# A change to a kernel

A Trainium2 kernel in Tile. Each change is traced through the code before it is run; then its result is given, and at the end why.

## The inputs

From the reference program:

~~~python
D_MODEL = 1024
BATCH = 1
SEQ = 512
DEPTH = 1
GDN_HEADS = 8
GDN_DK = 128
GDN_DV = 128
GDN_CONV = 4
GDN_CHUNK = 64
DSA_HEADS = 8
DSA_KV_HEADS = 2
DSA_DH = 128
IDX_HEADS = 8
IDX_DIM = 64
TOPK_MAX = 256
Q_BLOCK = 128
D_FF = 2816
FFN_CONV = 3
EPS = 1e-6
GDN_QK_W = GDN_HEADS * GDN_DK
GDN_V_W = GDN_HEADS * GDN_DV
GDN_CONV_CH = 2 * GDN_QK_W + GDN_V_W
DSA_Q_W = DSA_HEADS * DSA_DH
DSA_KV_W = DSA_KV_HEADS * DSA_DH
IDX_Q_W = IDX_HEADS * IDX_DIM
IN_SPLITS = (GDN_CONV_CH, GDN_V_W, GDN_HEADS, GDN_HEADS,
             DSA_Q_W, DSA_KV_W, DSA_KV_W, IDX_Q_W, IDX_DIM, IDX_HEADS,
             D_MODEL, D_MODEL)
N_IN = GDN_CONV_CH + GDN_V_W + 2 * GDN_HEADS + DSA_Q_W + 2 * DSA_KV_W + IDX_Q_W + IDX_DIM + IDX_HEADS + 2 * D_MODEL
kernel_name = "hybrid_gdn_dsa_convglu_block"
_drawn_inputs = setup_inputs
def setup_inputs(seed: int = 0) -> dict:
    key = jax.random.key(seed)
    ks = jax.random.split(key, 16)
    f32 = jnp.float32
    def nrm(k, shape, scale):
        return jax.random.normal(k, shape, f32) * scale
    x = nrm(ks[0], (BATCH, SEQ, D_MODEL), 1.0)
    norm1_g = 1.0 + nrm(ks[1], (DEPTH, D_MODEL), 0.02)
    w_in = nrm(ks[2], (DEPTH, D_MODEL, N_IN), D_MODEL ** -0.5)
    gdn_conv_w = nrm(ks[3], (DEPTH, GDN_CONV, GDN_CONV_CH), GDN_CONV ** -0.5)
    gdn_a_log = jnp.log(jax.random.uniform(ks[4], (DEPTH, GDN_HEADS), f32, 1.0, 16.0))
    dt = jnp.exp(jax.random.uniform(ks[5], (DEPTH, GDN_HEADS), f32, math.log(1e-3), math.log(1e-1)))
    gdn_dt_bias = dt + jnp.log(-jnp.expm1(-dt))
    gdn_norm_g = 1.0 + nrm(ks[6], (DEPTH, GDN_DV), 0.02)
    idx_k_norm_g = 1.0 + nrm(ks[7], (DEPTH, IDX_DIM), 0.02)
    branch_gate_b = nrm(ks[8], (DEPTH, 2 * D_MODEL), 0.02)
    w_out = nrm(ks[9], (DEPTH, D_MODEL, D_MODEL), D_MODEL ** -0.5)
    norm2_g = 1.0 + nrm(ks[10], (DEPTH, D_MODEL), 0.02)
    ffn_w_up = nrm(ks[11], (DEPTH, D_MODEL, 2 * D_FF), D_MODEL ** -0.5)
    ffn_conv_w = nrm(ks[12], (DEPTH, FFN_CONV, 2 * D_FF), FFN_CONV ** -0.5)
    ffn_conv_b = nrm(ks[13], (DEPTH, 2 * D_FF), 0.02)
    ffn_w_down = nrm(ks[14], (DEPTH, D_FF, D_MODEL), D_FF ** -0.5)
    final_g = 1.0 + nrm(ks[15], (D_MODEL,), 0.02)
    return {"x": x, "norm1_g": norm1_g, "w_in": w_in, "gdn_conv_w": gdn_conv_w,
            "gdn_a_log": gdn_a_log, "gdn_dt_bias": gdn_dt_bias, "gdn_norm_g": gdn_norm_g,
            "idx_k_norm_g": idx_k_norm_g, "branch_gate_b": branch_gate_b, "w_out": w_out,
            "norm2_g": norm2_g, "ffn_w_up": ffn_w_up, "ffn_conv_w": ffn_conv_w,
            "ffn_conv_b": ffn_conv_b, "ffn_w_down": ffn_w_down, "final_g": final_g}
def setup_inputs(seed=0):
    import zlib
    import numpy as np
    out = dict(_drawn_inputs(seed))
    spreads = {}
    factors = {'norm1_g': 3.31,
     'gdn_norm_g': 8.0,
     'idx_k_norm_g': 6.686,
     'branch_gate_b': 8.0,
     'norm2_g': 11.738,
     'ffn_conv_b': 11.428,
     'final_g': 8.203}
    for name, (base, spread) in spreads.items():
        noise = np.random.default_rng([zlib.crc32(name.encode()), seed]).standard_normal(out[name].shape)
        drawn = base * np.exp(spread * noise) if base else spread * noise
        out[name] = __import__('jax').numpy.asarray(drawn.astype(out[name].dtype))
    for name, factor in factors.items():
        out[name] = (out[name] * factor).astype(out[name].dtype)
    return out
~~~

## The kernel

This version passes the check below.

~~~python
import numpy as np
from contextlib import ExitStack
import concourse.bass as bass
import concourse.tile as tile
from concourse import mybir
from concourse._compat import with_exitstack
from concourse.masks import make_identity
F = mybir.dt.float32
R = mybir.dt.float32r
I32 = mybir.dt.int32
AF = mybir.ActivationFunctionType
OP = mybir.AluOpType
AX = mybir.AxisListType
PSUM = bass.MemoryType.PSUM
DRAM = bass.MemoryType.DRAM
D = 1024
S = 512
NT = S // 128
KT = D // 128
H = 8
HH = 4
DK = 128
IDXD = 64
TOPK = 128
FF = 2816
NF = FF // 128
EPS = 1e-6
NEG = -1e30
TAKEN = -3e38
_QKV, _Z, _A, _B, _DQ, _DKV, _DV, _IQ, _IK, _IW, _GA, _GB = (
    0, 3072, 4096, 4104, 4112, 5136, 5392, 5648, 6160, 6224, 6232, 7256)
_GATES = [("z", 0), ("z", 1), ("ga", 0), ("ga", 1), ("gb", 0), ("gb", 1), ("gb", 2), ("gb", 3),
          ("z", 2), ("z", 3), ("ga", 2), ("ga", 3)]
def _in_chunks():
    t = []
    t.append(("dv", [_DV, _DV + 128]))
    t.append(("small", None))
    t += [("iq", [_IQ + 256 * j, _IQ + 256 * j + 128]) for j in range(2)]
    gdn = [[("gdn", [_QKV + 1024 * part + 512 * hh + 256 * j + 128 * i for i in range(2)])
            for part in (1, 0, 2) for j in range(2)] for hh in range(2)]
    dsa = [("dk", [_DKV, _DKV + 128])]
    dsa += [("dq", [_DQ + 256 * j, _DQ + 256 * j + 128]) for j in range(4)]
    t += gdn[0] + dsa + gdn[1]
    off = {"z": _Z, "ga": _GA, "gb": _GB}
    t += [(k, [off[k] + 256 * j, off[k] + 256 * j + 128]) for k, j in _GATES]
    return t
def _pack_weights(w_in, w_out, w_up, w_down):
    out = []
    def chunk(w, starts):
        c = np.concatenate([w[:, s:s + 128] for s in starts], axis=1)
        c = c.reshape(2, 4, 128, 256).transpose(0, 2, 1, 3).reshape(2, 128, 1024)
        out.extend([c[0], c[1]])
    for kind, starts in _in_chunks():
        if kind == "small":
            c = np.zeros((D, 128), w_in.dtype)
            c[:, 0:64] = w_in[:, _IK:_IK + 64]
            c[:, 64:80] = w_in[:, _A:_A + 16]
            c[:, 80:88] = w_in[:, _IW:_IW + 8]
            out.append(c.reshape(8, 128, 128).transpose(1, 0, 2).reshape(128, 1024))
        else:
            chunk(w_in, starts)
    for j in range(4):
        chunk(w_out, [256 * j, 256 * j + 128])
    for f in range(NF):
        chunk(w_up, [128 * f, FF + 128 * f])
    for half in range(2):
        c = w_down[:, 512 * half:512 * half + 512].reshape(NF // 2, 2, 128, 512)
        out.extend(c.transpose(0, 2, 1, 3).reshape(NF // 2, 128, 1024))
    return np.ascontiguousarray(np.stack(out))
DUMP = None
@with_exitstack
def hybrid_block(ctx: ExitStack, tc: tile.TileContext, x: bass.AP, wp: bass.AP, chan: bass.AP,
                 rows: bass.AP, out: bass.AP):
    nc = tc.nc
    V, A, P, T = nc.vector, nc.scalar, nc.gpsimd, nc.tensor
    def dump(name, ap):
        if DUMP is not None:
            DUMP(nc, name, ap)
    const = ctx.enter_context(tc.tile_pool(name="const", bufs=1))
    psum = ctx.enter_context(tc.tile_pool(name="psum", bufs=1, space=PSUM))
    dram = ctx.enter_context(tc.tile_pool(name="dram", bufs=1, space=DRAM))
    def acc(name="acc"):
        return psum.tile([128, 512], F, name=name, tag="acc", bufs=3)
    def tp(name="tp"):
        return psum.tile([128, 512], F, name=name, tag="tp", bufs=2)
    def ptb(name="pT"):
        return psum.tile([128, 512], F, name=name, tag="pT", bufs=1)
    def rec(name="rec"):
        return psum.tile([128, 512], F, name=name, tag="rec", bufs=2)
    def bcast(row0, n, parts=128):
        return bass.AP(tensor=rows.tensor, offset=rows.offset + row0, ap=[[0, parts], [1, n]])
    ident = const.tile([128, 128], F, name="ident")
    make_identity(nc, ident)
    ones = const.tile([128, 128], F, name="ones")
    V.memset(ones, 1.0)
    triu = const.tile([128, 128], F, name="triu")
    P.affine_select(out=triu, in_=ones, pattern=[[1, 128]], base=0, channel_multiplier=-1,
                    compare_op=OP.is_ge, fill=0.0)
    ch = const.tile([128, 288], F, name="ch")
    rv = const.tile([128, 208], F, name="rv")
    fw = ch[:, 96:228].rearrange("p (t w) -> p t w", w=3)
    fb = ch[:, 228:272]
    g1, g2n = ch[:, 272:280], ch[:, 280:288]
    warm = const.tile([128, 1], F, name="warm")
    A.activation(warm, ones[:, 0:1], AF.Sqrt)
    def after(ins, before):
        tc.add_manual_dep(ins.ins, before.ins.name,
                          mybir.DependencyInfo(mybir.DependencyClass.NoSync, mybir.DependencyReason.DATA),
                          reason="order")
        return ins
    def rsqrt(y, v, tmp, it):
        V.tensor_scalar(it, v.bitcast(I32), -0.5, 1597463007.0, op0=OP.mult, op1=OP.add)
        cur = it.bitcast(F)
        for _ in range(3):
            V.scalar_tensor_tensor(tmp, cur, -0.5, cur, op0=OP.mult, op1=OP.mult)
            V.tensor_mul(tmp, tmp, v)
            V.scalar_tensor_tensor(y, tmp, 1.5, cur, op0=OP.add, op1=OP.mult)
            cur = y
    def rsqrt_of(v, n, name):
        sc = const.tile([128, 3, n], F, name=name + "_sc", tag="rsc%d" % n, bufs=2)
        it = const.tile([128, n], I32, name=name + "_it", tag="rit%d" % n, bufs=2)
        rsqrt(sc[:, 0], v, sc[:, 1], it)
        return sc[:, 0]
    eps = const.tile([128, 1], F, name="eps")
    V.memset(eps, EPS)
    neps = const.tile([128, 1], F, name="neps")
    V.memset(neps, -0.5 * EPS)
    def part_of(ss, name, bufs, part=(eps, neps), eng=V):
        p = const.tile([128, 2], F, name=name, bufs=bufs)
        eng.tensor_scalar(p[:, 0:1], ss, 1.0 / D, part[0], op0=OP.mult, op1=OP.add)
        eng.tensor_scalar(p[:, 1:2], ss, -0.5 / D, part[1], op0=OP.mult, op1=OP.add)
        return p[:, 0:1], p[:, 1:2]
    def rms_of(ss, part=(eps, neps)):
        w = const.tile([128, 5], F, name="rms", bufs=4)
        nv = w[:, 0:1]
        root = A.activation(w[:, 1:2], ss, AF.Sqrt, scale=1.0 / D, bias=part[0])
        V.tensor_scalar(nv, ss, -0.5 / D, part[1], op0=OP.mult, op1=OP.add)
        V.reciprocal(w[:, 2:3], w[:, 1:2])
        V.tensor_scalar(w[:, 3:4], w[:, 2:3], w[:, 2:3], nv, op0=OP.mult, op1=OP.mult)
        V.tensor_scalar(w[:, 4:5], w[:, 3:4], 1.5, w[:, 2:3], op0=OP.add, op1=OP.mult)
        return w[:, 4:5], root
    def load_sqrt(after):
        A.activation(warm, after, AF.Sqrt, scale=0.0, bias=ones[:, 0:1])
    pipe = ctx.enter_context(tc.tile_pool(name="pipe", bufs=1))
    pos = [0]
    def load():
        raw = pipe.tile([128, 1024], F, name="raw", bufs=3)
        nc.sync.dma_start(raw, wp[pos[0]])
        pos[0] += 1
        hi = pipe.tile([128, 1024], R, name="whi", bufs=3)
        lo = pipe.tile([128, 1024], R, name="wlo", bufs=3)
        return raw, hi, lo
    def piece(lo_engine):
        raw, hi, lo = load()
        A.copy(hi, raw)
        lo_engine.tensor_sub(lo, raw, hi.bitcast(F))
        return hi, lo
    def passes(o, lhs, rhs, first, last, shared=False):
        (lh, ll), (rh, rl) = lhs, rhs
        a = T.matmul(o, lh, rl, start=first, stop=False, skip_group_check=shared)
        T.matmul(o, ll, rh, start=False, stop=False, skip_group_check=shared)
        return a, T.matmul(o, lh, rh, start=False, stop=last, skip_group_check=shared)
    def cols(pc, k, n, c0, c1):
        return tuple(w.rearrange("p (k c) -> p k c", c=n)[:, k, c0:c1] for w in pc)
    uTh = const.tile([128, KT, S], R, name="uTh", tag="uTh")
    uTl = const.tile([128, KT, S], R, name="uTl", tag="uTl")
    def transpose_split(src, g, th, tl, tb, pool, tag):
        for q in range(2):
            p = tp("xT")
            for k in range(4):
                T.transpose(p[:, 128 * k:128 * k + 128], src[:, 512 * q + 128 * k:512 * q + 128 * k + 128],
                            ident)
            ug = pool.tile([128, 512], F, name="ug", **tag)
            uv = ug.rearrange("p (k t) -> p k t", t=128)
            V.tensor_mul(uv, p.rearrange("p (k t) -> p k t", t=128),
                         g[:, 4 * q:4 * q + 4].unsqueeze(2).to_broadcast([128, 4, 128]))
            o = (slice(None), slice(4 * q, 4 * q + 4), slice(128 * tb, 128 * tb + 128))
            A.copy(th[o], uv)
            (V, P)[q].tensor_sub(tl[o], uv, th[o].bitcast(F))
    wz = psum.tile([128, 512], F, name="wz", tag="rec", bufs=2)
    for i in range(24):
        T.transpose(wz[:, 0:128], ident, ident)
    st1 = tc.alloc_tile_pool(name="st1", bufs=1, reuse_waits="tile")
    xt = [st1.tile([128, D], F, name="xt", bufs=4) for _ in range(NT)]
    uv0 = st1.tile([128, KT, 128], F, name="uv0")
    def load_x(tb):
        nc.sync.dma_start(xt[tb], x[128 * tb:128 * tb + 128])
    for q in range(2):
        nc.sync.dma_start(xt[0][:, 512 * q:512 * q + 512], x[0:128, 512 * q:512 * q + 512])
    load_x(1)
    nc.sync.dma_start(ch, chan)
    dvp = [load(), load()]
    load_x(2)
    sp = load()
    load_x(3)
    nc.sync.dma_start(rv, bcast(5120, 208))
    dps = [acc().rearrange("p (t c) -> p t c", c=256) for _ in range(2)]
    sacc = acc()
    def norm(tb):
        xn = st1.tile([128, D], F, name="xn", bufs=2)
        ss = const.tile([128, 2], F, name="ss1", bufs=2)
        if tb > 0:
            A.activation(xn, xt[tb], AF.Square, accum_out=ss[:, 0:1])
            r, root = rms_of(ss[:, 0:1])
            V.tensor_scalar(xn[:, 0:512], xt[tb][:, 0:512], r, None, op0=OP.mult)
            A.activation(xn[:, 512:], xt[tb][:, 512:], AF.Identity, scale=r)
            transpose_split(xn, g1, uTh, uTl, tb, st1, {"bufs": 3})
            return root
        A.activation(xn[:, 0:512], xt[tb][:, 0:512], AF.Square, accum_out=ss[:, 0:1])
        part = part_of(ss[:, 0:1], "sp1", 1)
        V.scalar_tensor_tensor(xn[:, 512:], xt[tb][:, 512:], 1.0, xt[tb][:, 512:], op0=OP.mult,
                               op1=OP.mult, accum_out=ss[:, 1:2])
        r, root = rms_of(ss[:, 1:2], part)
        for qs in (slice(0, 256), slice(256, 512), slice(512, 1024)):
            v = V.tensor_scalar(xn[:, qs], xt[tb][:, qs], r, None, op0=OP.mult)
        for q in range(2):
            p = tp("xT")
            for k in range(4):
                T.transpose(p[:, 128 * k:128 * k + 128],
                            xn[:, 512 * q + 128 * k:512 * q + 128 * k + 128], ident)
            for k in range(0, 4, 2):
                kk = 4 * q + k
                v = after(V.tensor_mul(
                    uv0[:, kk:kk + 2], p[:, 128 * k:128 * k + 256].rearrange("p (k t) -> p k t", t=128),
                    g1[:, kk:kk + 2].unsqueeze(2).to_broadcast([128, 2, 128])), v)
    def split(raw, hi, lo):
        for eng, c in ((V, slice(0, 512)), (P, slice(512, 1024))):
            A.copy(hi[:, c], raw[:, c])
            eng.tensor_sub(lo[:, c], raw[:, c], hi[:, c].bitcast(F))
    def dv_mm(tb):
        for kk in range(KT):
            raw, *pc = dvp[kk // 4]
            o = dps[tb // 2][:, tb % 2]
            if tb == 0:
                T.matmul(o, uv0[:, kk], cols([raw], kk % 4, 256, 0, 256)[0], start=kk == 0,
                         stop=kk == KT - 1, skip_group_check=True)
            else:
                t = slice(128 * tb, 128 * tb + 128)
                passes(o, (uTh[:, kk, t], uTl[:, kk, t]), cols(pc, kk % 4, 256, 0, 256),
                       kk == 0 and tb % 2 == 0, kk == KT - 1, shared=True)
    def small_mm(q):
        t = slice(256 * q, 256 * q + 256)
        for k in range(KT):
            passes(sacc[:, t], cols(sp[1:], k, 128, 0, 128), (uTh[:, k, t], uTl[:, k, t]), k == 0, k == KT - 1)
    norm(0)
    root = norm(1)
    for p in dvp:
        split(*p)
    A.copy(uTh[:, :, 0:128], uv0)
    P.tensor_sub(uTl[:, :, 0:128], uv0, uTh[:, :, 0:128].bitcast(F))
    dv_mm(0)
    root = norm(2)
    split(*sp)
    dv_mm(1)
    root = norm(3)
    small_mm(0)
    dv_mm(2)
    dv_mm(3)
    small_mm(1)
    st1.release()
    cw = const.tile([128, 24, 4], F, name="cw")
    P.tensor_scalar(cw, ch[:, 0:96].rearrange("p (t w) -> p t w", w=4), 0.5, None, op0=OP.mult)
    dtb, alog = rv[:, 0:8], rv[:, 8:16]
    ikg = rv[:, 144:208]
    gng = const.tile([128, 128], F, name="gng")
    P.tensor_scalar(gng, rv[:, 16:144], 0.5, None, op0=OP.mult)
    def u_blk(k, tb):
        return uTh[:, k, 128 * tb:128 * tb + 128], uTl[:, k, 128 * tb:128 * tb + 128]
    def token_major(eng):
        pcs = [piece(eng), piece(eng)]
        ps = [acc().rearrange("p (t c) -> p t c", c=256) for _ in range(2)]
        for i in range(2):
            for tb in range(NT):
                for k in range(4):
                    kk = 4 * i + k
                    passes(ps[tb // 2][:, tb % 2], u_blk(kk, tb), cols(pcs[i], k, 256, 0, 256),
                           kk == 0 and tb % 2 == 0, kk == KT - 1, shared=True)
        return ps
    def channel_major(eng):
        pcs = [piece(eng), piece(V)]
        ps = [acc(), acc()]
        for i, pc in enumerate(pcs):
            for t in range(2):
                for k in range(4):
                    kk = 4 * i + k
                    passes(ps[t], cols(pc, k, 256, 128 * t, 128 * t + 128), (uTh[:, kk], uTl[:, kk]),
                           kk == 0, kk == KT - 1)
        return ps
    PR = tc.alloc_tile_pool(name="PR", bufs=1, side="right", reuse_waits="tile")
    PL = tc.alloc_tile_pool(name="PL", bufs=1, reuse_waits="tile")
    def half_kb(name):
        return PR.tile([128, 512], F, name=name, tag="dqo", bufs=9)
    mask = PR.tile([128, 1280], F, name="mask")
    m_off = [0, 128, 384, 768]
    dv = PR.tile([128, NT, 256], F, name="dv", tag="k4", bufs=2)
    for j, p in enumerate(dps):
        A.copy(dv[:, 2 * j:2 * j + 2], p)
    smT = PR.tile([128, 512], F, name="smT", tag="y", bufs=2)
    A.copy(smT, sacc)
    smp = tp("smp")
    for tb in range(NT):
        T.transpose(smp[:, 128 * tb:128 * tb + 128], smT[:, 128 * tb:128 * tb + 128], ident)
    sm = PR.tile([128, NT, 128], F, name="sm", tag="t", bufs=3)
    V.tensor_copy(sm, smp.rearrange("p (t c) -> p t c", c=128))
    def red(o, i, op=OP.add):
        V.tensor_reduce(o, i, axis=AX.X, op=op)
    ikn = PR.tile([128, NT, 2, IDXD], F, name="ikn", tag="t", bufs=3)
    st = const.tile([128, 4, NT], F, name="lnst")
    red(st[:, 0], sm[:, :, 0:64])
    V.tensor_scalar(st[:, 0], st[:, 0], 1.0 / IDXD, None, op0=OP.mult)
    V.tensor_sub(ikn[:, :, 0], sm[:, :, 0:64], st[:, 0].unsqueeze(2).to_broadcast([128, NT, IDXD]))
    V.tensor_mul(ikn[:, :, 1], ikn[:, :, 0], ikn[:, :, 0])
    red(st[:, 1], ikn[:, :, 1])
    V.tensor_scalar(st[:, 1], st[:, 1], 1.0 / IDXD, EPS, op0=OP.mult, op1=OP.add)
    r = rsqrt_of(st[:, 1], NT, "rik")
    for tb in range(NT):
        V.scalar_tensor_tensor(ikn[:, tb, 0], ikn[:, tb, 0], r[:, tb:tb + 1], ikg, op0=OP.mult, op1=OP.mult)
    V.tensor_copy(ikn[:, :, 1], ikn[:, :, 0])
    ikp = tp("ikp")
    for tb in range(NT):
        T.transpose(ikp[:, 128 * tb:128 * tb + 128], ikn[:, tb].rearrange("p a c -> p (a c)"), ident)
    ikh = PR.tile([128, 512], R, name="ikh", tag="ik", bufs=2)
    ikl = PR.tile([128, 512], R, name="ikl", tag="ik", bufs=2)
    A.copy(ikh, ikp)
    V.tensor_sub(ikl, ikp, ikh.bitcast(F))
    iw = const.tile([128, NT, 8], F, name="iw")
    V.tensor_scalar(iw, sm[:, :, 80:88], float((H ** -0.5) * (IDXD ** -0.5)), None, op0=OP.mult)
    def sc8(name):
        return const.tile([128, NT, H], F, name=name)
    def b8(ap):
        return ap.unsqueeze(1).to_broadcast([128, NT, H])
    beta, gd, G, GL, eG, neG, kde, dl = (sc8(n) for n in ("beta", "gd", "G", "GL", "eG", "neG", "kde", "dl"))
    s0, s1, s2 = sc8("s0"), sc8("s1"), sc8("s2")
    A.activation(beta, sm[:, :, 72:80], AF.Tanh, scale=0.5)
    V.tensor_scalar(beta, beta, 0.5, 0.5, op0=OP.mult, op1=OP.add)
    na = const.tile([128, H], F, name="na")
    after(A.activation(na, alog, AF.Exp), root)
    V.tensor_scalar(na, na, -1.0, None, op0=OP.mult)
    V.tensor_add(s0, sm[:, :, 64:72], b8(dtb))
    V.scalar_tensor_tensor(s1, s0, -1.0, s0, op0=OP.mult, op1=OP.min)
    A.activation(s1, s1, AF.Exp)
    V.tensor_scalar(s2, s1, 2.0, None, op0=OP.add)
    V.reciprocal(s2, s2)
    V.tensor_mul(s1, s1, s2)
    V.tensor_mul(s2, s1, s1)
    V.tensor_scalar(gd, s2, 1.0 / 17, 1.0 / 15, op0=OP.mult, op1=OP.add)
    for c in (13, 11, 9, 7, 5, 3, 1):
        V.tensor_mul(gd, gd, s2)
        V.tensor_scalar(gd, gd, 1.0 / c, None, op0=OP.add)
    V.tensor_mul(gd, gd, s1)
    V.tensor_scalar(s0, s0, 0.0, None, op0=OP.max)
    V.scalar_tensor_tensor(gd, gd, 2.0, s0, op0=OP.mult, op1=OP.add)
    V.tensor_mul(gd, gd, b8(na))
    gp = tp("gp")
    g2 = gd.rearrange("p t h -> p (t h)")
    T.matmul(gp[:, 0:32], triu, g2, start=True, stop=True)
    T.matmul(gp[:, 32:64], ones, g2, start=True, stop=True)
    V.tensor_copy(G, gp[:, 0:32].rearrange("p (t h) -> p t h", h=H))
    V.tensor_copy(GL, gp[:, 32:64].rearrange("p (t h) -> p t h", h=H))
    A.activation(eG, G, AF.Exp)
    V.tensor_scalar(neG, eG, -1.0, None, op0=OP.mult)
    A.activation(dl, GL, AF.Exp)
    V.tensor_sub(kde, GL, G)
    A.activation(kde, kde, AF.Exp)
    nG = sc8("nG")
    V.tensor_scalar(nG, G, -1.0, None, op0=OP.mult)
    gt = tp("gt")
    T.transpose(gt[0:32, 0:128], G.rearrange("p t h -> p (t h)"), ident)
    gts = const.tile([32, 128], F, name="gts")
    V.tensor_copy(gts, gt[0:32, 0:128])
    gdr = dram.tile([32, 128], F, name="gdr")
    A.dma_start(gdr, gts)
    iq = []
    for j in range(2):
        for t, p in enumerate(channel_major(P)):
            for s in range(2):
                q = PR.tile([128, 512], R, name="iq", tag="dqo", bufs=9)
                src = p[64 * s:64 * s + 64]
                A.copy(q[0:64], src)
                V.tensor_sub(q[64:128], src, q[0:64].bitcast(F))
                iq.append(q)
    score = {}
    for b in range(1, NT):
        n = 128 * (b + 1)
        score[b] = mask[:, m_off[b]:m_off[b] + n]
        for h in range(H):
            p = tp("rel")[:, :n]
            T.matmul(p, iq[h][:, 128 * b:128 * b + 128], ikh[:, :n], start=True, stop=False)
            T.matmul(p, iq[h][:, 128 * b:128 * b + 128], ikl[:, :n], start=False, stop=True)
            w = iw[:, b, h:h + 1]
            rl = PR.tile([128, 512], F, name="rl", tag="p", bufs=4)[:, :n]
            A.activation(rl, p, AF.Relu)
            if h == 0:
                V.tensor_scalar(score[b], rl, w, 0.0, op0=OP.mult, op1=OP.add)
            else:
                V.scalar_tensor_tensor(score[b], rl, w, score[b], op0=OP.mult, op1=OP.add)
        P.affine_select(out=score[b][:, n - 128:], in_=score[b][:, n - 128:], pattern=[[-1, 128]], base=0,
                        channel_multiplier=1, compare_op=OP.is_ge, fill=NEG)
    def conv_silu(p, ti, dst=None):
        y = PR.tile([128, 512], F, name="y", bufs=2)
        t = PR.tile([128, 512], F, name="t", bufs=3)
        with tc.high_priority():
            A.copy(t, p)
        V.tensor_scalar(y, t, cw[:, ti, 3:4], None, op0=OP.mult)
        for s in range(1, 4):
            V.scalar_tensor_tensor(y[:, s:], t[:, :512 - s], cw[:, ti, 3 - s:4 - s], y[:, s:],
                                   op0=OP.mult, op1=OP.add)
        A.activation(t, y, AF.Tanh)
        dst = t if dst is None else dst
        V.scalar_tensor_tensor(dst, t, 1.0, y, op0=OP.add, op1=OP.mult)
        return dst
    oA = []
    rqs = []
    def gdn_half(hh):
        hs = slice(HH * hh, HH * hh + HH)
        kT = PL.tile([128, HH, 512], F, name="kT", bufs=2)
        qT = PL.tile([128, HH, 512], F, name="qT")
        kt = PL.tile([128, NT, HH, 128], F, name="kt")
        vt = PL.tile([128, NT, HH, 128], F, name="vt")
        MT = PL.tile([128, NT, HH, 128], F, name="MT")
        at = PR.tile([128, NT, HH, 128], F, name="at", bufs=2)
        def sc(name, n=1):
            return const.tile([128, n, NT, HH], F, name=name, bufs=2)
        ssk, ssq = sc("ssk"), sc("ssq")
        sqj = PL.tile([128, 128], F, name="sqj", bufs=1)
        def sumsq(src, dst, keep):
            for c in range(NT):
                p = rec("kqt")
                for h in range(HH):
                    T.transpose(p[:, 128 * h:128 * h + 128], src[:, h, 128 * c:128 * c + 128], ident)
                for h in range(HH):
                    A.activation(sqj, p[:, 128 * h:128 * h + 128], AF.Square, accum_out=dst[:, 0, c, h:h + 1])
                if keep is not None:
                    V.tensor_copy(keep[:, c], p.rearrange("p (h d) -> p h d", d=128))
        for j in range(2):
            for t, p in enumerate(channel_major(P)):
                conv_silu(p, 8 + HH * hh + 2 * j + t, kT[:, 2 * j + t])
        sumsq(kT, ssk, kt)
        V.tensor_scalar(ssk, ssk, EPS, None, op0=OP.add)
        rk0 = rsqrt_of(ssk.rearrange("p o t h -> p (o t h)"), 16, "rk").rearrange("p (t h) -> p t h", h=HH)
        ks = sc("ks", 5)
        rk, mk, nk, bk, kd = (ks[:, i] for i in range(5))
        V.tensor_copy(rk, rk0)
        V.tensor_mul(bk, rk, beta[:, :, hs])
        V.tensor_mul(mk, bk, rk)
        V.tensor_mul(nk, rk, ssk[:, 0])
        V.tensor_mul(kd, rk, kde[:, :, hs])
        for j in range(2):
            for t, p in enumerate(channel_major(P)):
                conv_silu(p, HH * hh + 2 * j + t, qT[:, 2 * j + t])
        sumsq(qT, ssq, None)
        V.tensor_scalar(ssq, ssq, EPS, None, op0=OP.add)
        rq = sc("rq")
        rq0 = rsqrt_of(ssq.rearrange("p o t h -> p (o t h)"), 16, "rq")
        V.tensor_scalar(rq.rearrange("p o t h -> p (o t h)"), rq0, float(DK ** -0.5), None, op0=OP.mult)
        for c in range(NT):
            ge = PL.tile([128, 2, HH, 128], F, name="ge", tag="g4", bufs=2)
            r0 = c * H + HH * hh
            A.dma_start(ge[:, 0], bass.AP(tensor=gdr.tensor, offset=gdr.offset + r0 * 128,
                                          ap=[[0, 128], [128, HH], [1, 128]]))
            P.affine_select(out=ge[:, 1], in_=ge[:, 0], pattern=[[0, HH], [1, 128]], base=0,
                            channel_multiplier=-1, compare_op=OP.is_ge, fill=NEG)
            for h in range(HH):
                A.activation(ge[:, 1, h], ge[:, 1, h], AF.Exp, bias=nG[:, c, HH * hh + h:HH * hh + h + 1])
            A.activation(ge[:, 0], ge[:, 0], AF.Exp)
            cs = slice(128 * c, 128 * c + 128)
            for h2 in range(2):
                p = rec("kk").rearrange("p (h a i) -> p h a i", h=2, a=2)
                for i in range(2):
                    h = 2 * h2 + i
                    T.matmul(p[:, i, 0], kT[:, h, cs], kT[:, h, cs], start=True, stop=True)
                    T.matmul(p[:, i, 1], kT[:, h, cs], qT[:, h, cs], start=True, stop=True)
                for i in range(2):
                    h = 2 * h2 + i
                    V.scalar_tensor_tensor(MT[:, c, h], p[:, i, 0], mk[:, c, h:h + 1], ge[:, 1, h],
                                           op0=OP.mult, op1=OP.mult)
                    V.scalar_tensor_tensor(at[:, c, h], p[:, i, 1], rk[:, c, h:h + 1], ge[:, 1, h],
                                           op0=OP.mult, op1=OP.mult)
            P.tensor_mul(qT[:, :, cs], qT[:, :, cs], ge[:, 0])
            for h in range(HH):
                A.activation(kt[:, c, h], kt[:, c, h], AF.Identity, scale=kd[:, c, h:h + 1])
        for j in range(2):
            for t, p in enumerate(channel_major(P)):
                h = 2 * j + t
                vT = conv_silu(p, 16 + HH * hh + h)
                pv = rec("vt").rearrange("p (c d) -> p c d", d=128)
                for c in range(NT):
                    T.transpose(pv[:, c], vT[:, 128 * c:128 * c + 128], ident)
                for c in range(NT):
                    A.activation(vt[:, c, h], pv[:, c], AF.Identity, scale=nk[:, c, h:h + 1])
        bl = dram.tile([64, 1024], F, name="bl%d" % hh)
        def blk(b):
            return bass.AP(tensor=bl.tensor, offset=bl.offset + 1024 * b,
                           ap=[[32, 32], [4096, 16], [1, 32]])
        MTf = MT.rearrange("p c h i -> p (c h) i")
        for b in range(4):
            A.dma_start(blk(b), MTf[32 * b:32 * b + 32, :, 32 * b:32 * b + 32])
        nn = PL.tile([64, 32, 32], F, name="nn", tag="g4", bufs=2)
        A.dma_start(nn, bl.rearrange("p (j i) -> p j i", i=32))
        wi = PL.tile([64, 32, 32], F, name="wi", tag="g4", bufs=2)
        tw = PL.tile([64, 256], F, name="tw")
        V.tensor_scalar(wi, nn, -1.0, None, op0=OP.mult)
        V.memset(wi.rearrange("p j i -> p (j i)")[:, 0:1024:33], 1.0)
        for j in range(1, 31):
            m = 31 - j
            w = tw[:, :j * m].rearrange("p (r i) -> p r i", i=m)
            V.tensor_mul(w, wi[:, 0:j, j:j + 1].to_broadcast([64, j, m]),
                         nn[:, j:j + 1, j + 1:].to_broadcast([64, j, m]))
            V.tensor_sub(wi[:, 0:j, j + 1:], wi[:, 0:j, j + 1:], w)
        A.dma_start(bl.rearrange("p (j i) -> p j i", i=32), wi)
        for b in range(4):
            A.dma_start(MTf[32 * b:32 * b + 32, :, 32 * b:32 * b + 32], blk(b))
        UT = PL.tile([128, 16, 64], F, name="UT", tag="g4", bufs=2)
        V.memset(UT[0:32, :, 32:64], 0.0)
        for b in range(3):
            V.transpose(UT[32 * b:32 * b + 32, :, 32 * (b % 2):32 * (b % 2) + 32],
                        MTf[32 * b:32 * b + 32, :, 32 * b:32 * b + 32])
        yt = PL.tile([128, 16, 32], F, name="yt", tag="St")
        p1 = rec("m1").rearrange("p (n i) -> p n i", i=32)
        for n in range(16):
            for a in (0, 64):
                T.matmul(p1[a + 32:a + 64, n], MTf[a:a + 32, n, a + 32:a + 64], UT[a:a + 32, n, 0:32],
                         start=True, stop=True)
        for a in (32, 96):
            V.tensor_copy(yt[a:a + 32], p1[a:a + 32])
        p2 = rec("m2").rearrange("p (n i) -> p n i", i=32)
        for n in range(16):
            for a in (0, 64):
                T.matmul(p2[a:a + 32, n], yt[a + 32:a + 64, n], MTf[a + 32:a + 64, n, a + 32:a + 64],
                         start=True, stop=True)
            T.matmul(p2[32:64, n], MTf[32:64, n, 32:64], yt[32:64, n], start=True, stop=True)
        for a in (0, 64):
            V.tensor_scalar(MTf[a:a + 32, :, a + 32:a + 64], p2[a:a + 32], -1.0, None, op0=OP.mult)
        V.tensor_scalar(UT[32:64, :, 0:32], p2[32:64], -1.0, None, op0=OP.mult)
        y2 = PL.tile([128, 16, 64], F, name="y2", tag="g4", bufs=2)
        for q in range(2):
            p3 = rec("m3").rearrange("p (n i) -> p n i", i=64)
            for n in range(8):
                T.matmul(p3[64:128, n], MTf[0:64, 8 * q + n, 64:128], UT[0:64, 8 * q + n], start=True, stop=True)
            A.copy(y2[64:128, 8 * q:8 * q + 8], p3[64:128])
        for q in range(2):
            p4 = rec("m4").rearrange("p (n i) -> p n i", i=64)
            for n in range(8):
                T.matmul(p4[0:64, n], y2[64:128, 8 * q + n], MTf[64:128, 8 * q + n, 64:128], start=True, stop=True)
            V.tensor_scalar(MTf[0:64, 8 * q:8 * q + 8, 64:128], p4[0:64], -1.0, None, op0=OP.mult)
        St = PL.tile([128, HH, 128], F, name="St", tag="St")
        for c in range(NT):
            cs = slice(128 * c, 128 * c + 128)
            g = HH * hh
            if c:
                ps = rec("kS").rearrange("p (h d) -> p h d", d=128)
                for h in range(HH):
                    T.matmul(ps[:, h], kT[:, h, cs], St[:, h], start=True, stop=True)
                for h in range(HH):
                    V.scalar_tensor_tensor(vt[:, c, h], ps[:, h], neG[:, c, g + h:g + h + 1], vt[:, c, h],
                                           op0=OP.mult, op1=OP.add)
            ps = rec("TR").rearrange("p (h d) -> p h d", d=128)
            for h in range(HH):
                T.matmul(ps[:, h], MT[:, c, h], vt[:, c, h], start=True, stop=True)
            for h in range(HH):
                A.activation(vt[:, c, h], ps[:, h], AF.Identity, scale=bk[:, c, h:h + 1])
            po = rec("o").rearrange("p (h d) -> p h d", d=128)
            if c + 1 < NT:
                pu = rec("upd").rearrange("p (h d) -> p h d", d=128)
                for h in range(HH):
                    T.matmul(pu[:, h], kt[:, c, h], vt[:, c, h], start=True, stop=True)
            for h in range(HH):
                if c:
                    T.matmul(po[:, h], qT[:, h, cs], St[:, h], start=True, stop=False)
                T.matmul(po[:, h], at[:, c, h], vt[:, c, h], start=not c, stop=True)
            if c + 1 < NT:
                if c:
                    for h in range(HH):
                        V.scalar_tensor_tensor(St[:, h], St[:, h], dl[:, c, g + h:g + h + 1], pu[:, h],
                                               op0=OP.mult, op1=OP.add)
                else:
                    V.tensor_copy(St, pu)
            A.copy(at[:, c], po)
        so = sc("so")
        for c in range(NT):
            for h in range(HH):
                A.activation(sqj, at[:, c, h], AF.Square, scale=rq[:, 0, c, h:h + 1],
                             accum_out=so[:, 0, c, h:h + 1])
        sof = so.rearrange("p o t h -> p (o t h)")
        V.tensor_scalar(sof, sof, 1.0 / DK, EPS, op0=OP.mult, op1=OP.add)
        f = sc("f")
        V.tensor_mul(f.rearrange("p o t h -> p (o t h)"), rsqrt_of(sof, 16, "ro"),
                     rq.rearrange("p o t h -> p (o t h)"))
        for c in range(NT):
            for h in range(HH):
                V.scalar_tensor_tensor(at[:, c, h], at[:, c, h], f[:, 0, c, h:h + 1], gng,
                                       op0=OP.mult, op1=OP.mult)
        dump("oA%d" % hh, at)
        oA.append(at)
    gdn_half(0)
    V.memset(mask[:, 0:128], 0.0)
    P.affine_select(out=mask[:, 0:128], in_=mask[:, 0:128], pattern=[[-1, 128]], base=0,
                    channel_multiplier=1, compare_op=OP.is_ge, fill=NEG)
    for b in range(1, NT):
        n = 128 * (b + 1)
        top = const.tile([128, 8], F, name="top", bufs=2)
        for i in range(TOPK // 8):
            V.max(top, score[b])
            V.match_replace(score[b], top, score[b], TAKEN)
        V.tensor_scalar(score[b], score[b], -2e38, NEG, op0=OP.is_gt, op1=OP.mult)
    dk = PR.tile([128, 2, 512], F, name="dk", tag="k4", bufs=2)
    for t, p in enumerate(channel_major(P)):
        A.copy(dk[:, t], p)
    dq = []
    for j in range(4):
        for t, p in enumerate(channel_major(P)):
            q = half_kb("dq")
            A.copy(q, p)
            dq.append(q)
    gdn_half(1)
    oB = []
    sd = float(DK ** -0.5)
    def attend_a(h, b):
        n = 128 * (b + 1)
        pl = tp("lg")
        T.matmul(pl[:, :n], dq[h][:, 128 * b:128 * b + 128], dk[:, h // 4, :n], start=True, stop=True)
        pe = PR.tile([128, 512], F, name="pe", tag="p", bufs=4)[:, :n]
        rs = const.tile([128, 3], F, name="rs", bufs=3)
        V.tensor_add(pe, pl[:, :n], mask[:, m_off[b]:m_off[b] + n])
        red(rs[:, 0:1], pe, OP.max)
        V.tensor_scalar(rs[:, 0:1], rs[:, 0:1], -sd, None, op0=OP.mult)
        A.activation(pe, pe, AF.Exp, scale=sd, bias=rs[:, 0:1], accum_out=rs[:, 1:2])
        V.reciprocal(rs[:, 2:3], rs[:, 1:2])
        return pl[:, 0:128], pe, rs
    def attend_b(h, b, po, pe, rs):
        n = 128 * (b + 1)
        pt = ptb()[:, :n]
        for k in range(b + 1):
            T.transpose(pt[:, 128 * k:128 * k + 128], pe[:, 128 * k:128 * k + 128], ident)
        pT = PR.tile([128, 512], F, name="pT", tag="ik", bufs=2)[:, :n]
        A.copy(pT, pt)
        for k in range(b + 1):
            T.matmul(po, pT[:, 128 * k:128 * k + 128], dv[:, k, 128 * (h // 4):128 * (h // 4) + 128],
                     start=k == 0, stop=k == b)
        if b == 0:
            oB.append(half_kb("oB").rearrange("p (b d) -> p b d", d=128))
        A.activation(oB[h][:, b], po, AF.Identity, scale=rs[:, 2:3])
    items = [(h, b) for h in range(H) for b in range(NT)]
    st = attend_a(*items[0])
    for i, it in enumerate(items):
        nxt = attend_a(*items[i + 1]) if i + 1 < len(items) else None
        attend_b(*it, *st)
        st = nxt
    PL.release()
    FL = tc.alloc_tile_pool(name="FL", bufs=1, reuse_waits="tile")
    h_t = FL.tile([128, NT, D], F, name="h")
    for tb in range(NT):
        nc.sync.dma_start(h_t[:, tb], x[128 * tb:128 * tb + 128])
    def big(pool, name):
        return pool.tile([128, 2, 512], R, name=name, tag="big", bufs=8 if pool is FL else 14)
    mix = [[big(FL, "mix") for _ in range(2)] for _ in range(4)]
    def gate_bias(off):
        gb = PR.tile([128, 256], F, name="gbias", bufs=2)
        A.dma_start(gb, bcast(2048 + off, 256))
        return gb.unsqueeze(1).to_broadcast([128, 2, 256])
    def tmp(name):
        return PR.tile([128, 512], F, name=name, tag="t", bufs=3).rearrange("p (t c) -> p t c", c=256)
    def gated(o, p, bias):
        t = tmp("tg")
        V.tensor_add(t, p, bias)
        A.activation(t, t, AF.Tanh, scale=0.5)
        V.scalar_tensor_tensor(o, t, 1.0, o, op0=OP.add, op1=OP.mult)
    def z_chunk(j):
        for t2, p in enumerate(token_major(P)):
            t = tmp("tz")
            A.activation(t, p, AF.Tanh, scale=0.5)
            V.scalar_tensor_tensor(t, t, 1.0, p, op0=OP.add, op1=OP.mult)
            o = oAv[j][:, 2 * t2:2 * t2 + 2]
            P.tensor_mul(o, o, t)
    def ga_chunk(j):
        bias = gate_bias(256 * j)
        for t2, p in enumerate(token_major(P)):
            gated(oAv[j][:, 2 * t2:2 * t2 + 2], p, bias)
    def gb_chunk(j):
        bias = gate_bias(1024 + 256 * j)
        for t2, p in enumerate(token_major(P)):
            tb = slice(2 * t2, 2 * t2 + 2)
            t = tmp("tg")
            V.tensor_add(t, p, bias)
            A.activation(t, t, AF.Tanh, scale=0.5)
            for i in range(2):
                o = oB[2 * j + i][:, tb]
                V.scalar_tensor_tensor(o, t[:, :, 128 * i:128 * i + 128], 1.0, o, op0=OP.add, op1=OP.mult)
    def mix_chunk(j):
        for t2 in range(2):
            tb = slice(2 * t2, 2 * t2 + 2)
            pm = tp("mixT").rearrange("p (i t d) -> p i t d", i=2, t=2)
            for i in range(2):
                o = oB[2 * j + i][:, tb]
                V.tensor_add(o, o, oAv[j][:, tb, 128 * i:128 * i + 128])
                for t in range(2):
                    T.transpose(pm[:, i, t], o[:, t], ident)
            ts = slice(256 * t2, 256 * t2 + 256)
            pmv = pm.rearrange("p i t d -> p i (t d)")
            A.copy(mix[j][0][:, :, ts], pmv)
            V.tensor_sub(mix[j][1][:, :, ts], pmv, mix[j][0][:, :, ts].bitcast(F))
    oAv = [oA[j // 2].rearrange("p t h d -> p t (h d)")[:, :, 256 * (j % 2):256 * (j % 2) + 256] for j in range(4)]
    for kind, j in _GATES:
        {"z": z_chunk, "ga": ga_chunk, "gb": gb_chunk}[kind](j)
        if kind == "gb" and j < 2:
            mix_chunk(j)
        if kind == "ga" and j >= 2:
            mix_chunk(j)
    hTh = const.tile([128, KT, S], R, name="hTh", tag="uTh")
    hTl = const.tile([128, KT, S], R, name="hTl", tag="uTl")
    g2b = [half_kb("g2b") for _ in range(2)]
    for q in range(2):
        nc.sync.dma_start(g2b[q], bcast(1024 + 512 * q, 512))
    ss2 = const.tile([128, NT, 4], F, name="ss2")
    load_sqrt(oAv[3][:, 3, 255:256])
    sp2, hns, hg = [], [], []
    mark = done = None
    def channels(tb, hn, order=None):
        nonlocal mark
        for q in range(2):
            p = (tp, rec)[tb % 2]("hT")
            for k in range(4):
                t = T.transpose(p[:, 128 * k:128 * k + 128],
                                hn[q][:, 128 * k:128 * k + 128], ident)
                if order is not None:
                    t = order = after(t, order)
            pv = p.rearrange("p (k t) -> p k t", t=128)
            o = (slice(None), slice(4 * q, 4 * q + 4), slice(128 * tb, 128 * tb + 128))
            A.copy(hTh[o], pv)
            v = V.tensor_sub(hTl[o], pv, hTh[o].bitcast(F))
            if q == 0:
                mark = v
        return t
    sq2 = PR.tile([128, 256], F, name="sq2", tag="y", bufs=2)
    for j in range(4):
        pcs = [piece(V), piece(V)]
        if j < 3:
            ps = [acc().rearrange("p (t c) -> p t c", c=256) for _ in range(2)]
            ps = [ps[tb // 2][:, tb % 2] for tb in range(NT)]
        else:
            ps = [acc()[:, 0:256], acc()[:, 0:256], acc()[:, 0:256], ptb()[:, 0:256]]
        def mm(i, tb):
            nonlocal done
            for k in range(4):
                kk = 4 * i + k
                lhs = tuple(m[:, kk % 2, 128 * tb:128 * tb + 128] for m in mix[kk // 2])
                t = None
                if j == 3 and tb >= 2 and kk == (3, 4)[tb - 2]:
                    t = channels(tb - 2, hns[tb - 2], done[1])
                done = passes(ps[tb], lhs, cols(pcs[i], k, 256, 0, 256),
                              kk == 0 and (tb % 2 == 0 or j == 3), kk == KT - 1, shared=j < 3)
                if t is not None:
                    after(done[0], t)
        if j < 3:
            for i in range(2):
                for tb in range(NT):
                    mm(i, tb)
        for tb in range(NT):
            if j == 3:
                mm(0, tb)
                mm(1, tb)
            hv = h_t[:, tb, 256 * j:256 * j + 256]
            V.scalar_tensor_tensor(hv, ps[tb], 0.5, hv, op0=OP.mult, op1=OP.add)
            A.activation(sq2, hv, AF.Square, accum_out=ss2[:, tb, j:j + 1])
            if j == 2:
                red(ss2[:, tb, 0:1], ss2[:, tb, 0:3])
                sp2.append(part_of(ss2[:, tb, 0:1], "sp2", 4))
                hg.append(PR.tile([128, 512], F, name="hg", tag="p", bufs=4))
                P.tensor_mul(hg[tb], h_t[:, tb, 0:512], g2b[0])
            if j == 3:
                hn = PR.tile([128, 512], F, name="hn", tag="k4", bufs=2)
                r, _ = rms_of(ss2[:, tb, 3:4], sp2[tb])
                for q in range(2):
                    qs = slice(512 * q, 512 * q + 512)
                    if q == 0:
                        A.activation(hg[tb], hg[tb], AF.Identity, scale=r)
                    else:
                        V.scalar_tensor_tensor(hn, h_t[:, tb, qs], r, g2b[q], op0=OP.mult, op1=OP.mult)
                hns.append((hg[tb], hn))
    dump("h", h_t)
    act = []
    def ffn_conv(p, ti):
        y = FR.tile([128, 512], F, name="fy", bufs=4)
        A.activation(y, p, AF.Identity, scale=fw[:, ti, 2:3], bias=fb[:, ti:ti + 1])
        for s in range(1, 3):
            V.scalar_tensor_tensor(y[:, s:], p[:, :512 - s], fw[:, ti, 2 - s:3 - s], y[:, s:],
                                   op0=OP.mult, op1=OP.add)
        return y
    def up_mm(ps, pcs, i, t, tok, late=None):
        nonlocal done
        for k in range(4):
            kk = 4 * i + k
            m = None
            if late is not None and k == late[1]:
                m = channels(late[0], hns[late[0]], done[1])
            done = passes(ps[t][:, tok], cols(pcs[i], k, 256, 128 * t, 128 * t + 128),
                          (hTh[:, kk, tok], hTl[:, kk, tok]), kk == 0, kk == KT - 1)
            if m is not None:
                after(done[0], m)
    late = {(0, 0, 0, 1): (2, 3), (0, 0, 1, 1): (3, 1)}
    for f in range(NF):
        e = P if f < 2 else V
        pcs = [piece(e), piece(e)]
        ps = [acc(), acc()]
        toks = [slice(0, 256), slice(256, 512)] if f == 0 else [slice(0, 512)]
        for tok in toks:
            for i in range(2):
                for t in range(2):
                    up_mm(ps, pcs, i, t, tok, late.get((f, tok.start, i, t)))
        if f == 0:
            PR.release()
            FR = tc.alloc_tile_pool(name="FR", bufs=1, side="right", reuse_waits="tile")
        yg = ffn_conv(ps[0], f)
        yv = ffn_conv(ps[1], NF + f)
        A.activation(yg, yg, AF.Silu)
        V.tensor_mul(yg, yg, yv)
        a = big(FL if f < 8 else FR, "act")
        A.copy(a[:, 0], yg)
        V.tensor_sub(a[:, 1], yg, a[:, 0].bitcast(F))
        act.append(a)
    gf = FR.tile([128, D], F, name="gf")
    A.dma_start(gf, bcast(4 * 1024, D))
    sp3 = []
    load_sqrt(act[-1][:, 0, 511:512].bitcast(F))
    ss3 = const.tile([128, NT, 3], F, name="ss3")
    sq3 = FR.tile([128, 512], F, name="sq3", tag="fy", bufs=4)
    CUTS = [slice(0, 512)], [slice(0, 256), slice(256, 512)]
    def bank(tb, c):
        return ps[tb][:, c] if c.stop - c.start == 512 else ps[tb][c.start // 256][:, 0:256]
    def down_mm(i, pc, tb, cut):
        for c in cut:
            for k in range(2):
                kk = 2 * i + k
                a = tuple(act[kk][:, q, 128 * tb:128 * tb + 128] for q in range(2))
                passes(bank(tb, c), a, cols(pc, k, 512, c.start, c.stop), kk == 0, kk == NF - 1)
    for half in range(2):
        if half == 0:
            ps = [acc(), acc(), acc(), ptb("d0")]
        else:
            ps = [tp("d1"), tp("d1"), rec("d1"), (rec("d1"), acc("d1"))]
        last = []
        for i in range(NF // 2):
            pc = piece(V)
            if half == 1 and i >= NF // 2 - 2:
                last.append((i, pc))
                continue
            for tb in range(NT):
                down_mm(i, pc, tb, CUTS[half == 1 and tb == NT - 1])
        for tb in range(NT):
            cut = CUTS[half == 1 and tb == NT - 1]
            for c in cut:
                for i, pc in last:
                    down_mm(i, pc, tb, [c])
                hv = h_t[:, tb, 512 * half + c.start:512 * half + c.stop]
                V.tensor_add(hv, bank(tb, c), hv)
                n = 0 if half == 0 else 1 + c.start // 256
                A.activation(sq3[:, c], hv, AF.Square, accum_out=ss3[:, tb, n:n + 1])
                if c.stop == 256:
                    sp3[tb] = part_of(ss3[:, tb, n:n + 1], "sp3", 5, sp3[tb])
                if c.start == 0:
                    P.tensor_mul(hv, hv, gf[:, 512 * half + c.start:512 * half + c.stop])
            if half == 0:
                sp3.append(part_of(ss3[:, tb, 0:1], "sp3", 5))
                continue
            r, root = rms_of(ss3[:, tb, n:n + 1], sp3[tb])
            if tb == NT - 1:
                after(held(), root)
            o, ht = out[128 * tb:128 * tb + 128], h_t[:, tb]
            if len(cut) == 1:
                V.tensor_scalar(ht[:, 0:512], ht[:, 0:512], r, None, op0=OP.mult)
                def held(tb=tb, ht=ht, r=r):
                    a = A.activation(ht[:, 512:], ht[:, 512:], AF.Identity, scale=r)
                    nc.sync.dma_start(out[128 * tb:128 * tb + 128, 512:], ht[:, 512:])
                    return a
                if tb < NT - 2:
                    held()
            else:
                V.scalar_tensor_tensor(ht[:, 768:], ht[:, 768:], r, gf[:, 768:], op0=OP.mult, op1=OP.mult)
                A.activation(ht[:, 0:512], ht[:, 0:512], AF.Identity, scale=r)
                V.tensor_scalar(ht[:, 512:768], ht[:, 512:768], r, None, op0=OP.mult)
            nc.sync.dma_start(o[:, 0:512], ht[:, 0:512])
            if tb == NT - 1:
                nc.sync.dma_start(o[:, 512:], ht[:, 512:])
    FR.release()
    FL.release()
def _layout(inputs):
    a = {k: np.asarray(v) for k, v in inputs.items()}
    cw = a["gdn_conv_w"][0].T.reshape(24, 128, 4).transpose(1, 0, 2).reshape(128, 96)
    fw = a["ffn_conv_w"][0].T.reshape(44, 128, 3).transpose(1, 0, 2).reshape(128, 132)
    fb = a["ffn_conv_b"][0].reshape(44, 128).T
    gains = [a[k][0].reshape(KT, 128).T for k in ("norm1_g", "norm2_g")]
    rows = np.concatenate([a["norm1_g"][0], a["norm2_g"][0], a["branch_gate_b"][0], a["final_g"],
                           a["gdn_dt_bias"][0], a["gdn_a_log"][0], a["gdn_norm_g"][0], a["idx_k_norm_g"][0]])
    return {
        "x": np.ascontiguousarray(a["x"][0]),
        "wp": _pack_weights(a["w_in"][0], a["w_out"][0], a["ffn_w_up"][0], a["ffn_w_down"][0]),
        "chan": np.ascontiguousarray(np.concatenate([cw, fw, fb] + gains, axis=1)),
        "rows": np.ascontiguousarray(rows),
    }
def kernel(**inputs):
    import concourse.bacc as _bacc
    from concourse.bass_utils import run_bass_kernel_spmd as _run
    nc = _bacc.Bacc("TRN2", target_bir_lowering=False, num_devices=1)
    arrays, args = {}, []
    for name, a in _layout(inputs).items():
        arrays[f"in_{name}_dram"] = a
        args.append(nc.dram_tensor(f"in_{name}_dram", a.shape, mybir.dt.from_np(a.dtype), kind="ExternalInput").ap())
    args.append(nc.dram_tensor("out_0_dram", (S, D), F, kind="ExternalOutput").ap())
    with tile.TileContext(nc, schedule_with_timeline_sim=True) as tc:
        hybrid_block(tc, *args)
    r = _run(nc, [arrays], core_ids=[0])
    return r.results[0]["out_0_dram"].reshape(1, S, D)
~~~

## The check

Each version is built for the chip and then run in the instruction-level simulator with its race detector on. The run must end, and the outputs must be finite and agree with the reference within bounds. A version can fail by a data race, a semaphore race, a deadlock, NaN or inf, wrong values, a read of memory that it has not written, or a refusal by the build. The simulator fills memory that was never written with NaN and refuses most reads of bytes that still belong to an earlier tile. Tile gives a tile its slot at its first write; tiles of one tag take their slots in the order in which the code first writes them, while other ready work may be reordered; a deadlock over slots is found when the kernel is built.

## Change 1, to the kernel above

~~~diff
--- before.py
+++ after.py
@@ -147,7 +147,7 @@
         raw = pipe.tile([128, 1024], F, name="raw", bufs=3)
         nc.sync.dma_start(raw, wp[pos[0]])
         pos[0] += 1
-        hi = pipe.tile([128, 1024], R, name="whi", bufs=3)
+        hi = pipe.tile([128, 1024], R, name="whi", bufs=2)
         lo = pipe.tile([128, 1024], R, name="wlo", bufs=3)
         return raw, hi, lo
     def piece(lo_engine):
@@ -300,11 +300,11 @@
     smp = tp("smp")
     for tb in range(NT):
         T.transpose(smp[:, 128 * tb:128 * tb + 128], smT[:, 128 * tb:128 * tb + 128], ident)
-    sm = PR.tile([128, NT, 128], F, name="sm", tag="t", bufs=3)
+    sm = PR.tile([128, NT, 128], F, name="sm", tag="t", bufs=5)
     V.tensor_copy(sm, smp.rearrange("p (t c) -> p t c", c=128))
     def red(o, i, op=OP.add):
         V.tensor_reduce(o, i, axis=AX.X, op=op)
-    ikn = PR.tile([128, NT, 2, IDXD], F, name="ikn", tag="t", bufs=3)
+    ikn = PR.tile([128, NT, 2, IDXD], F, name="ikn", tag="t", bufs=5)
     st = const.tile([128, 4, NT], F, name="lnst")
     red(st[:, 0], sm[:, :, 0:64])
     V.tensor_scalar(st[:, 0], st[:, 0], 1.0 / IDXD, None, op0=OP.mult)
@@ -398,7 +398,7 @@
                         channel_multiplier=1, compare_op=OP.is_ge, fill=NEG)
     def conv_silu(p, ti, dst=None):
         y = PR.tile([128, 512], F, name="y", bufs=2)
-        t = PR.tile([128, 512], F, name="t", bufs=3)
+        t = PR.tile([128, 512], F, name="t", bufs=5)
         with tc.high_priority():
             A.copy(t, p)
         V.tensor_scalar(y, t, cw[:, ti, 3:4], None, op0=OP.mult)
@@ -659,7 +659,7 @@
         A.dma_start(gb, bcast(2048 + off, 256))
         return gb.unsqueeze(1).to_broadcast([128, 2, 256])
     def tmp(name):
-        return PR.tile([128, 512], F, name=name, tag="t", bufs=3).rearrange("p (t c) -> p t c", c=256)
+        return PR.tile([128, 512], F, name=name, tag="t", bufs=5).rearrange("p (t c) -> p t c", c=256)
     def gated(o, p, bias):
         t = tmp("tg")
         V.tensor_add(t, p, bias)
~~~

### Trace

1. The hunks, in order.
 - `load()`: tag `whi` goes from 3 slots to 2; `raw` and `wlo` stay at 3. Pool `pipe`, 4 KiB per partition per slot.
 - `sm` and `ikn`: tag `t` in PR, bufs 3 to 5.
 - `conv_silu`: `t`, bufs 3 to 5.
 - `tmp`: tag `t`, bufs 3 to 5. All four users of `t` in PR now say 5, and none is left at 3.

2. Space. `whi` frees 1024 × 4 = 4096 bytes. Tag `t` tiles are 512 × 4 = 2048 bytes (`sm`: 4 × 128 × 4 = 2048; `ikn`: 4 × 2 × 64 × 4 = 2048), and two more slots add 4096. While PR is open the sum is unchanged. PR is released before FR opens, so the FR phase only loses 4 KiB. During st1, PR is not yet open, so that phase shrinks too. Release of st1 and PL on the left and PR on the right keeps the same order; `pipe` is below PL on the left and 4 KiB smaller, PR is 4 KiB larger on the right. The gap between is equal. Space closes.

3. Is any point of the program holding three `whi` tiles live at once? A tile takes its slot at its first write, and the slot returns after its last accessor.
 The start: `dvp = [load(), load()]`, `sp = load()`. These make three `hi` tiles: dv0, dv1, sp. The first writes are in `split`: `A.copy(hi[:, c], raw[:, c])`. Order of the code: `norm(0)`, `norm(1)`, `split(*p)` for both dvp, the `uTh` copy, `dv_mm(0)`, `norm(2)`, `split(*sp)`, `dv_mm(1)`, `norm(3)`, `small_mm(0)`, `dv_mm(2)`, `dv_mm(3)`, `small_mm(1)`.

4. Slots by hand. `split(dv0)` takes whi slot 0, `split(dv1)` takes slot 1. `split(*sp)` needs a third: it must wait for the release of dv0's `hi`. The readers of dv0 `hi` on T are `dv_mm(1)`, `dv_mm(2)`, `dv_mm(3)`, through `cols(pc, kk % 4, ...)` with kk 0 to 3; `dv_mm(0)` reads only `raw`. The last reader is in `dv_mm(3)`, on T.

5. Does anything ahead of `dv_mm(3)` depend on sp's `hi`? `small_mm(0)` reads `cols(sp[1:], ...)`, that is hi and lo of sp, and is written on T before `dv_mm(2)` and `dv_mm(3)`. If T executes in code order, this is a cycle: sp `hi` waits for `dv_mm(3)`, `small_mm(0)` waits for sp `hi`, `dv_mm(3)` is behind `small_mm(0)`. But Tile's scheduler may reorder ready work, so T could be given `dv_mm(2)` and `dv_mm(3)` first. The data dependencies need testing.

6. Does `dv_mm(2)` depend on data from `small_mm(0)`? `dv_mm(2)` writes `dps[1]`, reads `uTh[:, kk, 256:384]` and dvp; `small_mm(0)` writes `sacc`. These are different acc tiles. No data edge. So `dv_mm(2)`, `dv_mm(3)` need only norm(2), norm(3) and the dv pieces.
 On the scalar engine the blocked `A.copy(hi[:, c], raw[:, c])` of sp stands before `norm(3)`'s activations in the code. `norm(3)` uses other tags, such as `xn` bufs 2, `ug` bufs 3, `rms`, and `tp` for its `xT` tiles. The `xn` slot of tb 3 (fourth `xn`) follows norm(1)'s. None is shared with `whi`. The scheduler emits wait conditions for a slot not free, and other ready work may pass; norm(3) can therefore go ahead.

7. Does the sp `lo` matter? `wlo` still has 3 slots: dv0, dv1, sp. `raw` has 3, all filled by DMA at the start. `lo` of sp depends on sp `hi`. No tile taken out of order: `whi` first writes come dv0, dv1, sp, then the next pieces.

8. Schedule with reordering: dv0 `hi`, dv1 `hi`; dv_mm(0), (1); norm(2), norm(3); dv_mm(2), dv_mm(3); dv0 released by dv_mm(3)'s kk 3; split(sp); small_mm(0), small_mm(1). No edge makes a cycle. The `shared` start flags hold: `dv_mm(2)` starts `dps[1]`, `dv_mm(3)` adds with start False, in order on the same tile.

9. The steady loops. `channel_major` and `token_major` make two pieces, then read both: two `hi` live. The next pair's first write waits for the readers of the previous pair's piece 0, which come earlier. W_out j=3: `mm(0, tb)`, `mm(1, tb)` alternate with two pieces: two live. FFN up: two pieces live, and for f = 0 both `toks` read the same two.

10. The last: `w_down`, `half == 1`: `last.append((i, pc))` for i = 9 and 10, both held to the end, NF // 2 = 11. Held pieces are i = 9 and 10, two of them. Piece 8's `down_mm` is written before either held one is consumed, and depends on neither. Pieces 9 and 10 fit 2 slots exactly after 7 and 8 drain. No third piece follows.

11. Tag `t` with five slots only loosens waits. `conv_silu` and the users of `tmp` write each tile wholly before reading, with `A.copy(t, p)`, `V.tensor_add(t, p, bias)` or `A.activation(t, p, AF.Tanh, scale=0.5)`; extra slots bring no unwritten read.

12. Weighing. The one place with three `hi` live is the start, steps 4 to 8. Whether it deadlocks turns on whether the scheduler passes `small_mm(0)`, blocked on sp's `hi`, for `dv_mm(2)` and `dv_mm(3)`. The statement that other ready work may be reordered supports passing; no dependency closes a cycle, since `dps[1]` and `sacc` are separate tiles. The riskiest new access is sp's `A.copy(hi[:, c], raw[:, c])` into dv0's slot, ordered by the release after `dv_mm(3)`. The forecast is a pass, at the cost of a stall, with a build-time deadlock the alternative.

Verdict before the run: it passes the check (chance of passing: 73 in 100).

### Result

The version deadlocked.

~~~text
DeadlockException: Deadlock detected!
Tile gbias_4630 (needed by I-4631, InstDMACopy from kernel.py::659) is waiting for a slot of tag 'gbias' (without tag= or offset=, a tile's tag is its name) of pool 'PR' (bufs=2); all of that tag's slots are held by gbias_4390, gbias_4510.
Tile whi_133 (needed by I-246, InstTensorCopy from kernel.py::228) is waiting for a slot of tag 'whi' (without tag= or offset=, a tile's tag is its name) of pool 'pipe' (bufs=2); all of that tag's slots are held by whi_124, whi_128.
Tile raw_593 (needed by I-594, InstDMACopy from kernel.py::148) is waiting for a slot of tag 'raw' (without tag= or offset=, a tile's tag is its name) of pool 'pipe' (bufs=3); all of that tag's slots are held by raw_131, raw_519, raw_525.
If the tiles on a line above must be live at the same time, raise bufs= for their tag or give some of them another tag.
  line 909, in kernel: with tile.TileContext(nc, schedule_with_timeline_sim=True) as tc:
~~~

## Trying a fix

The whi line says that whi_133, needed by I-246, waits while whi_124 and whi_128 hold both slots. Counted from the code, these are sp's `hi` and those of the two `dvp` pieces, last read in `dv_mm(3)`. Step 6 found no data edge from `small_mm(0)` to `dv_mm(2)`, but missed an order: `sacc` and `dps[1]` share tag `acc`, and the code writes `sacc` first, in `small_mm(0)`. So `dps[1]` waits for `small_mm(0)`, that for sp's `hi`, that for `dv_mm(3)`, and that for `dps[1]`. `bufs=2` on `whi` closed the ring. The raw_593 line, with raw_131 likely sp's `raw`, and the gbias_4630 line are likely work stalled behind it. The repair must end all `dvp` reads before sp is split or `sacc` written; moving both keeps every changed count.

~~~diff
--- before.py
+++ after.py
@@ -251,10 +251,10 @@
     dv_mm(0)
     root = norm(2)
-    split(*sp)
     dv_mm(1)
     root = norm(3)
-    small_mm(0)
     dv_mm(2)
     dv_mm(3)
+    split(*sp)
+    small_mm(0)
     small_mm(1)
     st1.release()
~~~

Both `dvp` pieces are fully read before sp's `hi` is first written, and tag `acc` is first written as `dps[0]`, `dps[1]`, `sacc`, so no wait points forward in the code. Later loops and the held pieces 9 and 10 need two `hi` at most. Space totals and arithmetic are unchanged by the move. The remaining risk is the added 4 KiB in PR, which `whi` gives back, or a later fault that the first one hid. Chance of passing: 90 in 100.

The patched version passed the check.

The pass, not on a chip, confirms that the two moves together end the deadlock with every changed count kept. No line of the message names tag `acc`; that link comes from the code and the first-write rule, and the pass agrees with it. The pass does not show that the `split(*sp)` move was needed: the slot rule already held the first write of sp's `hi` until the reads in `dv_mm(3)`. The "must" of the try is stricter than the rule: sp's `hi` needs only the slot of the first `dvp` piece, and `dps[1]` has only to be first written before `sacc`. The patch cures the fault and gives up running `small_mm(0)` ahead of `dv_mm(2)` and `dv_mm(3)`, which two `whi` slots could not allow. The printed code shows no other place to mend.

## Why change 1 failed

The check's rule decides the case: tiles of one tag are first written in the order in which the code writes them. It holds for PSUM accumulators as for any tag, with no data edge between the tiles. The starting kernel wrote its `acc` tiles in the same order; `bufs=3` on `whi` gave all three early pieces a slot, so nothing had to overtake `small_mm(0)`.

On a chip. The build stops while the instructions are being ordered, so no program exists and nothing reaches a chip.

The trace in hindsight. Steps 3 to 5 found the three live tiles and wrote down a ring, with `small_mm(0)` ahead of `dv_mm(3)`. Step 6 then dismissed it: "These are different acc tiles. No data edge." It assumed that only data edges hold work back.

Step 7 applied the first-write order to `whi` alone and concluded "No tile taken out of order". Step 8's schedule runs `dv_mm(2)` before `small_mm(0)`, which that order forbids. Step 12 repeats the error with "`dps[1]` and `sacc` are separate tiles".

The printed code showed it: `acc()` fixes `tag="acc", bufs=3`, and the calls run `dv_mm(0)`, `dv_mm(1)`, `small_mm(0)`, `dv_mm(2)`. Creation order, with both `dps` before `sacc`, does not count. The space arithmetic in step 2, 4096 bytes saved against 4096 added, is right. The patched version puts step 8's order of `dv_mm(2)`, `dv_mm(3)`, the split of sp and `small_mm` into the code and passes with the two slots kept.

To carry over. When a slot count is cut and a wait can only be met by letting later work pass earlier work, check the first-write order of every tag that the passing work would open, PSUM accumulators included. Free slots in that tag do not permit the overtaking.
